# A change to a kernel

A Trainium2 kernel in Tile. Each change is traced through the code before it is run; then its result is given, and at the end why.

## The inputs

From the reference program:

~~~python
D_MODEL = 1024
BATCH = 1
SEQ = 512
DEPTH = 2
HEAD_DIM = 64
GROUP_HEADS = 4
GROUP_WIDTH = GROUP_HEADS * HEAD_DIM
N_GROUPS = 4
D_MIX = N_GROUPS * GROUP_WIDTH
NSA_HEADS = GROUP_HEADS
GDN_HEADS = GROUP_HEADS
MLSTM_HEADS = GROUP_HEADS
CMP_STRIDE = 16
CMP_BLOCK = 2 * CMP_STRIDE
CMP_HIDDEN = 256
SLC_BLOCK = 64
N_SLC = 16
N_LOCAL_SLC = 2
WINDOW = 512
Q_BLOCK = 128
FORCE = 1e6
N_BUCKETS = 32
MAX_DISTANCE = 128
SC_WIDTH = 3
GDN_CONV = 4
GDN_CHUNK = 64
MLSTM_CHUNK = 64
D_FF = 2816
N_SUBLAYERS = 3
EPS = 1e-6
D_IN = sum(s for _, s in IN_LAYOUT)
D_MIX_2 = D_MODEL
D_SGU = D_MIX_2 // 2
SGU_GROUPS = 4
SGU_GROUP_DIM = D_SGU // SGU_GROUPS
CHUNK = 128
D_ATTN = D_MIX_2 - D_SGU
N_HEADS = 4
HEAD_DIM_2 = D_ATTN // N_HEADS // 2
V_HEAD_DIM = 2 * HEAD_DIM_2
ROT_DIM = HEAD_DIM_2 // 4
ROPE_THETA = 500000.0
CONV_WIDTH = 3
D_IN_2 = 2 * D_SGU + 3 * D_ATTN
_first_inputs = second_inputs
_narrow_inputs = second_inputs
_drawn_inputs = setup_inputs
def setup_inputs(seed=0):
    out = dict(first_inputs(seed))
    for name, value in second_inputs(seed + 1).items():
        if name != "x":
            out[name + "_2"] = value
    return out
def setup_inputs(seed=0):
    import zlib
    import numpy as np
    out = dict(_drawn_inputs(seed))
    spreads = {}
    factors = {'q_norm_g': 8.0,
     'k_norm_g': 8.0,
     'gdn_norm_g': 8.0,
     'mlstm_norm_g': 8.0,
     'mix_norm_g': 2.828,
     'lambda_q1_2': 4.917,
     'lambda_k1_2': 3.483}
    for name, (base, spread) in spreads.items():
        noise = np.random.default_rng([zlib.crc32(name.encode()), seed]).standard_normal(out[name].shape)
        drawn = base * np.exp(spread * noise) if base else spread * noise
        out[name] = jnp.asarray(drawn.astype(out[name].dtype))
    for name, factor in factors.items():
        out[name] = (out[name] * factor).astype(out[name].dtype)
    return out
~~~

## The kernel

This version passes the check below. Parts that the changes do not touch are left out, as marked.

~~~python
import math
from contextlib import ExitStack
import numpy as np
import concourse.bass as bass
import concourse.tile as tile
from concourse import mybir
from concourse._compat import with_exitstack
F32 = mybir.dt.float32
R = mybir.dt.float32r
I32 = mybir.dt.int32
AF = mybir.ActivationFunctionType
ALU = mybir.AluOpType
AX = mybir.AxisListType
PSUM = bass.MemoryType.PSUM
L, T, D, F = 2, 512, 1024, 2816
NF = F // 128
HALVES = ((0, 12), (12, 22))
EPS = 1e-6
NEG = -1e30
NT = 55
LNEXP = "natural_log_exp_and_others"
SILU = "silu_and_others"
GELU = "gelu_apprx_tanh_and_others"
LAMBDA_INIT = [0.8 - 0.6 * float(np.exp(-0.3 * l)) for l in range(L)]
def _layout(parts):
    at, n = {}, 0
    for name, w in parts:
        at[name] = (n, w)
        n += w
    return at, n
COLS, NCOLS = _layout([
    ("norm_g", 48), ("ada_b", 144), ("b_in", 56), ("xb", 2), ("alog", 2), ("qn", 2), ("kn", 2),
    ("gdn_g", 2), ("ml_g", 2), ("mix_g", 8), ("sc_w", 12), ("gdn_w", 48), ("pos", 64), ("t5", 4),
    ("attn_n", 16), ("ffn_n", 16), ("fin_n", 8), ("sgu_g", 8), ("subln", 2), ("cw", 264), ("cb", 88),
    ("lam", 8),
])
CONST, NCONST = _layout([
    ("ident", 128), ("ones", 128), ("blk64", 128), ("negT", 128), ("posS", 128), ("m1", 128), ("m2", 128),
    ("m4", 128), ("m8", 128), ("m16", 128), ("m32", 128), ("cneg", 128), ("tril", 128), ("rot", 128),
    ("sgn", 1), ("invf", 1), ("sumq", 32), ("cmask", 128), ("sel", 8),
])
def _constants():
    c = np.zeros((128, NCONST), np.float32)
    def put(name, a):
        s, w = CONST[name]
        c[: a.shape[0], s : s + w] = a.reshape(a.shape[0], w)
    p = np.arange(128)[:, None]
    f = np.arange(128)[None, :]
    same = (p // 64) == (f // 64)
    put("ident", (p == f))
    put("ones", np.ones((128, 128)))
    put("blk64", same)
    put("negT", np.where(same & (f >= p), 0.0, NEG))
    put("posS", np.where(same & (f < p), 0.0, -NEG))
    put("m1", ((p // 2 == f // 2) & (p % 2 == 1) & (f % 2 == 0)))
    for s in (2, 4, 8, 16, 32):
        put(f"m{s}", ((p // (2 * s) == f // (2 * s)) & (f % (2 * s) >= s) & (p % (2 * s) < s)))
# ... lines 58 to 77 left out
    rows = np.arange(128)[:, None]
# ... lines 79 to 81 left out
def _onehot():
    i = np.arange(1024)
    r = 511 - i
    nn = np.maximum(r, 0)
    nf = np.maximum(nn, 1).astype(np.float32)
    large = 16 + (np.log(nf / np.float32(16)) / np.float32(math.log(8.0)) * np.float32(16)).astype(np.int32)
    b = np.where(nn < 16, nn, np.minimum(large, 31))
    o = np.zeros((33, 1024), np.float32)
    o[b, i] = (r >= 0)
    o[32, i] = (r < 0)
    return o
@with_exitstack
def body(ctx: ExitStack, tc: tile.TileContext, a, out, stages=None):
    nc = tc.nc
    V, S, P, PE = nc.vector, nc.scalar, nc.gpsimd, nc.tensor
    if stages is None:
        stages = []
# ... lines 99 to 103 left out
    SETS = {AF.Ln: LNEXP, AF.Exp: LNEXP, AF.Silu: SILU, AF.Sin: SILU, AF.Gelu_apprx_tanh: GELU}
    tab_now = {"set": None, "load": None, "uses": []}
    def after(ins, names):
        for n in names:
            tc.add_manual_dep(ins, n, mybir.DependencyInfo(mybir.DependencyClass.NoSync, mybir.DependencyReason.DATA),
                              reason="act table")
    def act(dst, src, f, **kw):
        s = SETS.get(f)
        if s is not None and s != tab_now["set"]:
            ld = S.preload_act_table_set(s)
            after(ld.ins, tab_now["uses"])
            tab_now.update(set=s, load=ld.ins.name, uses=[])
        r = S.activation(dst, src, f, **kw)
        if s is not None:
            after(r.ins, [tab_now["load"]])
            tab_now["uses"].append(r.ins.name)
        return r
    const = ctx.enter_context(tc.tile_pool(name="const", bufs=1))
    acts = ctx.enter_context(tc.tile_pool(name="acts", bufs=1))
    wraw = ctx.enter_context(tc.tile_pool(name="wraw", bufs=3))
    wsp = ctx.enter_context(tc.tile_pool(name="wsp", bufs=4))
    ps = ctx.enter_context(tc.tile_pool(name="ps", bufs=1, space=PSUM))
    def pt(name="p"):
        return ps.tile([128, 512], F32, name=name, tag="ps", bufs=8)
    def tt(name="t", dt=F32):
        return acts.tile([128, T], dt, name=name, tag="t", bufs=NT)
    x = acts.tile([128, 8, T], F32, name="x")
    nc.sync.dma_start(x[:, 0:4, :], a["x"][:, 0:4, :])
    nc.sync.dma_start(x[:, 4:8, :], a["x"][:, 4:8, :])
    cols = const.tile([128, NCOLS], F32, name="cols")
    nc.sync.dma_start(cols, a["cols"])
    cbc = wraw.tile([128, D], F32, name="cbc", tag="raw")
    nc.sync.dma_start(cbc, a["c"])
    cst = const.tile([128, NCONST], F32, name="cst")
    nc.sync.dma_start(cst, a["const"])
    def K(name):
        s, w = CONST[name]
        return cst[:, s : s + w]
    def C(name, i, n=1):
        s, _ = COLS[name]
        return cols[:, s + i : s + i + n]
    ident = K("ident")
    ones = K("ones")
    blk64 = K("blk64")
    eps = const.tile([128, 1], F32, name="eps")
    V.memset(eps, EPS)
    sel = const.tile([128, 8], R, name="sel")
    S.copy(sel, K("sel"))
    def sel_head(b, h):
        return sel[:, b * 4 + h : b * 4 + h + 1].to_broadcast([128, 128])
    selp = const.tile([128, 4, 2, 64], R, name="selp")
    S.copy(selp, K("sel").rearrange("p (a b) -> p a b", b=2)[:, :, :, None].to_broadcast([128, 4, 2, 64]))
    def sel_pair(b, p):
        return selp[:, 2 * b + p].rearrange("p a b -> p (a b)")
    cond = const.tile([128, D], F32, name="cond")
    act(cond, cbc, AF.Silu)
    mod = const.tile([128, 144], F32, name="mod")
    V.memset(mod, 0.0)
    gcol = const.tile([128, 8], F32, name="gcol")
    scol = const.tile([128, 8], F32, name="scol")
    gate = const.tile([128, 8], F32, name="gate")
    units = []
    def add_w(ap, subs):
        units.append((ap, subs))
    def add_ada(l, i):
        units.append((a["ada"][l, i], ("ada", l, i)))
    ada_l = [0, 0]
    def ada_until(l, n):
        while ada_l[l] < n:
            add_ada(l, ada_l[l])
            ada_l[l] += 1
    def plan_ffn(w13, w2, l, ada=None):
        k = 0
        for k0, k1 in HALVES:
            for f in range(k0, k1):
                add_w(w13[l, f], [(0, 1024), (1024, 1024)])
                if ada and ada_l[ada[0]] < ada[1]:
                    ada_until(ada[0], min(ada[1], ada_l[ada[0]] + ada[2]))
                k += 1
            n = (k1 - k0) // 2 * 128
            for d in range(8):
                add_w(w2[l, d][:, k0 * 128 : k1 * 128], [(0, n), (n, n)])
    need_ada = any(s in ("ffn1", "mix", "ffn2") for s, _ in stages)
    for st, l in stages:
        if st == "ffn1":
            ada_until(l, 8)
            plan_ffn(a["f1w13"], a["f1w2"], l, (l, 36, 1))
        if st == "mix":
            ada_until(l, 24)
            for u in range(14):
                add_w(a["w_in"][l, u], [(0, 1024), (1024, 1024)] if u not in (10, 13) else [(0, 1024)])
                if u == 4:
                    ada_until(l, 36)
# ... lines 197 to 214 left out
    RB = 3
    raws = {}
    state = {"u": 0, "s": 0}
    ready = []
    def load(i):
        if i < len(units):
            n = units[i][0].shape[1]
            t = wraw.tile([128, 2048], F32, name="raw", tag="raw")
            nc.sync.dma_start(t[:, :n], units[i][0])
            raws[i] = t
    def split_one():
        u = state["u"]
        if u >= len(units):
            return False
        subs = units[u][1]
        t = raws[u]
        if subs[0] == "ada":
            _, l, i = subs
            for j in range(2):
                k = l * 72 + 2 * i + j
                V.scalar_tensor_tensor(t[:, j * D : (j + 1) * D], t[:, j * D : (j + 1) * D], 1.0, cond, op0=ALU.mult, op1=ALU.mult,
                                       accum_out=mod[:, k : k + 1])
            done = True
        else:
            o, n = subs[state["s"]]
            w = wsp.tile([128, 2, 1024], R, name="w", tag="w")
            S.copy(w[:, 0, :n], t[:, o : o + n])
            V.tensor_sub(w[:, 1, :n], t[:, o : o + n], w[:, 0, :n].bitcast(F32))
            ready.append(w)
            state["s"] += 1
            done = state["s"] == len(subs)
        if done:
            state["s"] = 0
            state["u"] = u + 1
            del raws[u]
            load(u + RB)
        return True
    def pump(n=2):
        while len(ready) < n:
            if not split_one():
                break
    for i in range(RB):
        load(i)
    def next_w():
        pump(1)
        w = ready.pop(0)
        pump(2)
        return w[:, 0], w[:, 1]
    def mm3(o, w, c, rhs, k, start, stop):
        wh, wl = w
        ah, al = rhs[k]
        c = slice(c * 128, c * 128 + 128)
        PE.matmul(o, wh[:, c], ah, start=start, stop=False)
        PE.matmul(o, wh[:, c], al, start=False, stop=False)
        PE.matmul(o, wl[:, c], ah, start=False, stop=stop)
    def hilo(src, bias=None):
        hi, lo = tt("hi", R), tt("lo", R)
        if bias is None:
            S.copy(hi, src)
            V.tensor_sub(lo, src, hi.bitcast(F32))
        else:
            act(hi, src, AF.Identity, bias=bias)
            V.scalar_tensor_tensor(lo, src, bias, hi.bitcast(F32), op0=ALU.add, op1=ALU.subtract)
        return hi, lo
    sums = {}
    def sum_sq(d):
        if d == 0:
            sums["s"] = tt("ss")
            act(sums["s"], x[:, 0, :], AF.Square)
        else:
            q = tt("sq")
            act(q, x[:, d, :], AF.Square)
            V.tensor_add(sums["s"], sums["s"], q)
    def rstd_of(src_ps, n, dst):
        act(dst, src_ps, AF.Ln, bias=eps, scale=1.0 / n)
        act(dst, dst, AF.Exp, scale=-0.5)
    def x_rstd():
        p = pt()
        PE.matmul(p, ones, sums["s"], start=True, stop=True)
        r = tt("rstd")
        rstd_of(p, D, r)
        return r
    def make_h(gc, sc):
        r = x_rstd()
        h = []
        for d in range(8):
            u = tt("u")
            V.scalar_tensor_tensor(u, x[:, d, :], gc[:, d : d + 1], r, op0=ALU.mult, op1=ALU.mult)
            h.append(hilo(u, None if sc is None else sc[:, d : d + 1]))
        return h
    def adaln(l, s):
        m = mod[:, l * 72 + s * 24 :]
        b = C("ada_b", l * 72 + s * 24, 24)
        V.tensor_add(scol, m[:, 0:8], b[:, 0:8])
        V.scalar_tensor_tensor(gcol, m[:, 8:16], 1.0, b[:, 8:16], op0=ALU.add, op1=ALU.add)
        V.tensor_mul(gcol, gcol, C("norm_g", (l * 3 + s) * 8, 8))
        return make_h(gcol, scol)
    def set_gate(l, s, f):
        V.tensor_add(gate, mod[:, l * 72 + s * 24 + 16 : l * 72 + s * 24 + 24], C("ada_b", l * 72 + s * 24 + 16, 8))
        if f != 1.0:
            V.tensor_scalar(gate, gate, f, None, op0=ALU.mult)
    def x_add(p, d, gated):
        if gated:
            V.scalar_tensor_tensor(x[:, d, :], p, gate[:, d : d + 1], x[:, d, :], op0=ALU.mult, op1=ALU.add)
        else:
            V.tensor_add(x[:, d, :], p, x[:, d, :])
    def ffn(l, sub, gated):
        h = adaln(l, sub) if gated else make_h(C("ffn_n", l * 8, 8), None)
        for hi, (k0, k1) in enumerate(HALVES):
            nk = k1 - k0
            gs = []
            for f in range(k0, k1):
                pr = []
                if f == 0:
                    wa, wb = next_w(), next_w()
                    pr = [pt(), pt()]
                    for k in range(8):
                        mm3(pr[0], wa, k, h, k, k == 0, k == 7)
                        mm3(pr[1], wb, k, h, k, k == 0, k == 7)
                else:
                    for _ in range(2):
                        w = next_w()
                        p = pt()
                        for k in range(8):
                            mm3(p, w, k, h, k, k == 0, k == 7)
                        pr.append(p)
                if gated:
                    s = tt("s")
                    act(s, pr[0], AF.Silu)
                    V.tensor_mul(s, s, pr[1])
                else:
                    c = []
                    for j, p in enumerate(pr):
                        y = tt("cv")
                        m = j * NF + f
                        wc = lambda i: C("cw", (l * 3 + i) * 44 + m)
                        act(y, p, AF.Identity, bias=C("cb", l * 44 + m), scale=wc(2))
                        V.scalar_tensor_tensor(y[:, 1:], p[:, : T - 1], wc(1), y[:, 1:], op0=ALU.mult, op1=ALU.add)
                        V.scalar_tensor_tensor(y[:, 2:], p[:, : T - 2], wc(0), y[:, 2:], op0=ALU.mult, op1=ALU.add)
                        c.append(y)
                    s = tt("s")
                    act(s, c[0], AF.Silu)
                    V.tensor_mul(s, s, c[1])
                gs.append(hilo(s))
            if hi == 0 and gated:
                set_gate(l, sub, 0.5)
            for d in range(8):
                p = pt()
                for j in range(2):
                    w = next_w()
                    for i in range(nk // 2):
                        k = j * (nk // 2) + i
                        mm3(p, w, i, gs, k, k == 0, k == nk - 1)
                x_add(p, d, gated)
                if hi == 1:
                    sum_sq(d)
    def project(h):
        w = next_w()
        p = pt()
        for k in range(8):
            mm3(p, w, k, h, k, k == 0, k == 7)
        return p
    def tok_project(h, n):
        t = [pt() for _ in range(4)]
        for u in range(4):
            wh, wl = next_w()
            for j in range(2):
                k = 2 * u + j
                c = slice(j * n, j * n + n)
                for i in range(4):
                    q = slice(i * 128, i * 128 + 128)
                    PE.matmul(t[i][:, :n], h[k][0][:, q], wh[:, c], start=k == 0, stop=False)
                    PE.matmul(t[i][:, :n], h[k][1][:, q], wh[:, c], start=False, stop=False)
                    PE.matmul(t[i][:, :n], h[k][0][:, q], wl[:, c], start=False, stop=k == 7)
        return t
    def out_project(y, gated):
        for d in range(8):
            w = next_w()
            p = pt()
            for k in range(8):
                mm3(p, w, k, y, k, k == 0, k == 7)
            x_add(p, d, gated)
            sum_sq(d)
    t5 = {}
    def t5_prep():
        tb = const.tile([128, 4, 256], F32, name="tb")
        tcb = const.tile([128, 4, 4, 32], F32, name="tcb")
        P.memset(tcb, NEG)
        with tc.tile_pool(name="t5d", bufs=1, space=bass.MemoryType.DRAM) as dp:
            oh = [tt("oh"), tt("oh")]
            for j in range(2):
                nc.sync.dma_start(oh[j][0:33, :], a["onehot"][:, j * 512 : (j + 1) * 512])
            tab = const.tile([33, 4], F32, name="tab")
            V.memset(tab, NEG)
            V.tensor_copy(tab[0:32, :], C("t5", 0, 4)[0:32, :])
            for h in range(4):
                rep = tt("rep")
                V.tensor_copy(rep[0:33, 0:128], tab[:, h : h + 1].to_broadcast([33, 128]))
                dr = dp.tile([128, 1024], F32, name="dr", bufs=4)
                for j in range(2):
                    rv = tt("rv")
                    p = pt("pt5")
                    PE.matmul(p, rep[0:33, 0:128], oh[j][0:33, :], start=True, stop=True)
                    S.copy(rv, p)
                    nc.sync.dma_start(dr[:, j * 512 : (j + 1) * 512], rv)
                w = [tt("tw"), tt("tw")]
                for j in range(2):
                    nc.sync.dma_start(w[j][:, : (512, 384)[j]],
                                      bass.AP(tensor=dr.tensor, offset=dr.offset + 127 + j * 512,
                                              ap=[[1023, 128], [1, (512, 384)[j]]]))
                V.tensor_scalar(tb[:, h, :], w[0][:, 256:512], w[0][:, 0:1], None, op0=ALU.subtract)
                for i in range(4):
                    if True:
                        c = [415 - 128 * i + 16 * n for n in range(31)]
                        k = sum(v < 512 for v in c)
                        if k:
                            V.tensor_scalar(tcb[:, i, h, 0:k], w[0][:, c[0] : c[k - 1] + 1 : 16], w[0][:, 0:1], None,
                                            op0=ALU.subtract)
                        if k < 31:
                            V.tensor_scalar(tcb[:, i, h, k:31], w[1][:, c[k] - 512 : c[30] - 511 : 16], w[0][:, 0:1],
                                            None, op0=ALU.subtract)
        t5["tb"], t5["tc"] = tb, tcb
    def bcol(c, n):
        return c[:, :, None].to_broadcast([128, c.shape[1], n])
    def bmat(m, n):
        return m[:, None, :].to_broadcast([128, n, m.shape[1]])
    def v4(p):
        return p.rearrange("p (a b) -> p a b", a=4)
    def weave(gens):
        gens = [[g, n] for g, n in gens]
        while gens:
            for e in list(gens):
                for _ in range(e[1]):
                    try:
                        next(e[0])
                    except StopIteration:
                        gens.remove(e)
                        break
    def a2(t):
        return t.rearrange("p (a b) -> p a b", a=2)
    def head_out(src, gcol, mul, y, k0):
        for p in range(2):
            q = tt("hq")
            act(q, src[p], AF.Square)
            pr = pt()
            PE.matmul(pr, blk64, q, start=True, stop=True)
            r = tt("hr")
            rstd_of(pr, 64, r)
            V.scalar_tensor_tensor(r, src[p], gcol, r, op0=ALU.mult, op1=ALU.mult)
            V.tensor_mul(r, r, mul[p])
            y[k0 + p] = hilo(r)
    def pair_out(src, gcols, y, k0):
        pr = pt()
        for p in range(2):
            q = tt("hq")
            act(q, src[p], AF.Square)
            PE.matmul(pr, ones, q, start=p == 0, stop=p == 1)
        r = tt("hr")
        rstd_of(pr, 256, r)
        for p in range(2):
            q = tt("hq")
            V.scalar_tensor_tensor(q, src[p], gcols[:, p : p + 1], r, op0=ALU.mult, op1=ALU.mult)
            y[k0 + p] = hilo(q)
    def mix(l):
        h = adaln(l, 1)
        set_gate(l, 1, 1.0)
        have = {}
        y = [None] * 8
        bi = lambda m: C("b_in", l * 28 + m)
        def conv(dst, src, w, k):
            V.tensor_scalar(dst, src, w(k - 1), None, op0=ALU.mult)
            for i in range(k - 2, -1, -1):
                d = k - 1 - i
                V.scalar_tensor_tensor(dst[:, d:], src[:, : T - d], w(i), dst[:, d:], op0=ALU.mult, op1=ALU.add)
        def proj():
            w = next_w()
            p = pt()
            for k in range(8):
                mm3(p, w, k, h, k, k == 0, k == 7)
                if k == 3:
                    yield
            have["p"] = p
            yield
        def dense():
# ... lines 499 to 548 left out
            kb = const.tile([128, 2], F32, name="kb")
# ... lines 550 to 585 left out
        def rows():
            while "conv" not in have:
                yield
            scal = have["scal"]
            sg = const.tile([128, 4, 16], F32, name="sgate")
            p = pt()
# ... lines 592 to 606 left out
            mc = const.tile([128, 1], F32, name="mc")
# ... lines 608 to 611 left out
            G, B = slice(32, 36), slice(96, 100)
# ... lines 613 to 616 left out
            R4 = const.tile([128, 8], R, name="R4")
            for q in (R1, R2, R3, R4):
                P.memset(q.bitcast(F32), 0.0)
            def put(dst, src, o0, o1):
                S.copy(dst[o0 : o0 + 4, :], src)
                V.tensor_sub(dst[o1 : o1 + 4, :], src, dst[o0 : o0 + 4, :].bitcast(F32))
# ... lines 623 to 638 left out
            mp8 = const.tile([128, 8], F32, name="mp8")
# ... lines 640 to 646 left out
            wo = const.tile([128, 8], F32, name="wo")
# ... lines 648 to 658 left out
            tcol = const.tile([128, 4, 4, 4], F32, name="tcol")
            V.tensor_copy(tcol, p.rearrange("p (i q r) -> p i q r", i=4, q=4)[:, :, :, 0:4])
            gw = const.tile([128, 4, 8], F32, name="gw")
# ... lines 662 to 664 left out
            V.tensor_copy(gw, p[:, 0:32].rearrange("p (a b) -> p a b", a=4))
            have["rows"] = (R1, R2, R3, tcol, gw)
            yield
        def gdn():
            while "rows" not in have:
                yield
            cqkv = have["conv"]
            cq, ck, cv = cqkv[0:2], cqkv[2:4], cqkv[4:6]
            R1, R2, R3, tcol, gw = have["rows"]
            sg = have["sg"]
            for m in range(4):
# ... lines 676 to 683 left out
            def tile_gen(tt_):
# ... lines 685 to 689 left out
                X, DT = tt("gX"), tt("gDT")
                V.tensor_sub(v4(X), v4(p), bcol(tcol[:, tt_, 1, :], 128))
                P.tensor_add(v4(DT), v4(X), bmat(K("negT"), 4))
                act(DT, DT, AF.Exp)
                P.tensor_add(v4(X), v4(X), bmat(K("posS"), 4))
# ... lines 695 to 705 left out
                A, PT = X, DT
# ... lines 707 to 709 left out
                P.tensor_mul(v4(PT), v4(A), bmat(K("m1"), 4))
# ... lines 711 to 735 left out
                be = const.tile([128, 4], F32, name="be", bufs=2)
# ... lines 737 to 816 left out
        def mlstm():
# ... lines 818 to 833 left out
            for tl in range(4):
# ... lines 835 to 839 left out
                X = tt("mX")
                V.tensor_sub(v4(X), v4(p), bcol(tcol[:, tl, 3, :], 128))
                P.tensor_sub(v4(X), v4(X), bmat(K("negT"), 4))
# ... lines 843 to 906 left out
        def nsa():
# ... lines 908 to 911 left out
            gq = const.tile([128, 2], F32, name="gq")
# ... lines 913 to 1001 left out
            mx = const.tile([128, 16], F32, name="mx")
# ... lines 1003 to 1024 left out
            def soft(hd, br):
# ... lines 1026 to 1028 left out
                sm = const.tile([128, 8], F32, name="sm", bufs=2)
# ... lines 1030 to 1044 left out
            def transposed(pp):
                p0, p1, p2 = pt(), pt(), pt()
                dst = [p0, p1, p2[:, 0:256], p2[:, 256:384]]
                for j in range(4):
                    for i in range(j, 4):
                        PE.transpose(dst[j][:, (i - j) * 128 : (i - j) * 128 + 128], pp[i][:, j * 128 : j * 128 + 128],
                                     ident)
                t = [tt("pT") for _ in range(3)]
                S.copy(t[0], p0)
                V.tensor_copy(t[1][:, 0:384], p1[:, 0:384])
                S.copy(t[2][:, 0:384], p2[:, 0:384])
                return [t[0], t[1][:, 0:384], t[2][:, 0:256], t[2][:, 256:384]]
            def av(hd, br, pp, last):
                hs = slice(64 * (hd % 2), 64 * (hd % 2) + 64)
                pT = transposed(pp)
                for j in range(4):
                    PE.matmul(po[hd // 2][hs, j * 128 : 512], vt[j][:, 384 + br * 64 : 448 + br * 64], pT[j], start=False,
                              stop=last and j == 3, skip_group_check=True)
# ... lines 1063 to 1079 left out
            pair_out(ya, C("mix_g", l * 4, 2), y, 0)
        weave([(dense(), 1), (rows(), 1), (gdn(), 1), (mlstm(), 1), (nsa(), 1)])
        for k in range(8):
            assert y[k] is not None
        have.clear()
        out_project(y, True)
    rope = {}
    def rope_prep():
        C_, S_ = tt("ropec"), tt("ropes")
        pi = tt("pos", I32)
        nc.sync.dma_start(pi, a["pos"])
        ang = tt("ang")
        V.tensor_copy(ang, pi)
        V.tensor_scalar(ang, ang, K("invf"), None, op0=ALU.mult)
        magic = 12582912.0
        for dst, off, add in ((S_, 0.0, 0.0), (C_, 0.25, math.pi / 2)):
            k, r = tt("k"), tt("r")
            V.tensor_scalar(k, ang, 1.0 / (2 * math.pi), off, op0=ALU.mult, op1=ALU.add)
            V.tensor_scalar(k, k, magic, None, op0=ALU.add)
            V.tensor_scalar(k, k, magic, None, op0=ALU.subtract)
            c1, c2 = 6.28125, 0.0019350051879882812
            c3 = 2 * math.pi - c1 - c2
            V.scalar_tensor_tensor(r, k, -c1, ang, op0=ALU.mult, op1=ALU.add)
            V.scalar_tensor_tensor(r, k, -c2, r, op0=ALU.mult, op1=ALU.add)
            V.scalar_tensor_tensor(r, k, -c3, r, op0=ALU.mult, op1=ALU.add)
            if add:
                V.tensor_scalar(r, r, add, None, op0=ALU.add)
            V.tensor_scalar(r, r, 3.1415925, -3.1415925, op0=ALU.min, op1=ALU.max)
            act(dst, r, AF.Sin)
        rope["c"], rope["s"] = C_, S_
    def mix2(l):
        h = make_h(C("attn_n", l * 8, 8), None)
        y = [None] * 8
        if not rope:
            rope_prep()
        lamt = const.tile([128, 8], F32, name="lamt")
        V.tensor_mul(lamt[:, 0:2], C("lam", l * 4, 2), C("lam", l * 4 + 2, 2))
# ... lines 1117 to 1119 left out
        V.tensor_sub(lamt[:, 4:5], lamt[:, 3:4], lamt[:, 2:3])
        V.tensor_scalar(lamt[:, 4:5], lamt[:, 4:5], -LAMBDA_INIT[l], None, op0=ALU.add)
        V.tensor_scalar(lamt[:, 5:6], C("subln", l), 1.0 - LAMBDA_INIT[l], None, op0=ALU.mult)
        u, vg = [], []
        for m in range(4):
            p = project(h)
            u.append(tt("gu"))
            act(u[m], p, AF.Gelu_apprx_tanh)
        tp = tok_project(h, 512)
        ssv = const.tile([128, 4, 4], F32, name="ssv")
# ... lines 1130 to 1138 left out
        ws, bs = tt("ws"), tt("bs")
# ... lines 1140 to 1175 left out
        def soft(hd):
            b = [tt("pp") for _ in range(6)]
            pp = [[b[j + 2][:, 384:512], b[j + 4][:, 0:256], b[j + 2][:, 0:384], b[j]] for j in range(2)]
            sm = const.tile([128, 16], F32, name="sm2", bufs=2)
# ... lines 1180 to 1197 left out
        def av(hd, pp):
            p0, p1, p2 = pt(), pt(), pt()
            dst = [p0, p1, p2[:, 0:256], p2[:, 256:384]]
            for j in range(4):
                for i in range(j, 4):
                    PE.transpose(dst[j][:, (i - j) * 128 : (i - j) * 128 + 128], pp[i][:, j * 128 : j * 128 + 128], ident)
            t = [tt("pT") for _ in range(3)]
            S.copy(t[0], p0)
            V.tensor_copy(t[1][:, 0:384], p1[:, 0:384])
            S.copy(t[2][:, 0:384], p2[:, 0:384])
            pT = [t[0], t[1][:, 0:384], t[2][:, 0:256], t[2][:, 256:384]]
            po = pt("po")
            for j in range(4):
                PE.matmul(po[:, j * 128 : 512], va[j][:, hd * 128 : hd * 128 + 128], pT[j], start=j == 0, stop=j == 3,
                          skip_group_check=True)
            q, r = tt("sq"), tt("rr")
            act(q, po, AF.Square)
            pr = pt()
            PE.matmul(pr, ones, q, start=True, stop=True)
            rstd_of(pr, 128, r)
            V.scalar_tensor_tensor(r, po, lamt[:, 5:6], r, op0=ALU.mult, op1=ALU.mult)
            y[4 + hd] = hilo(r)
# ... lines 1220 to 1226 left out
        out_project(y, False)
    for d in range(8):
        sum_sq(d)
    if need_ada:
        pump(2)
    if any(s == "mix" for s, _ in stages):
        t5_prep()
    for st, l in stages:
        if st == "ffn1":
            ffn(l, 0, True)
        if st == "ffn2":
            ffn(l, 2, True)
        if st == "cffn":
            ffn(l, 0, False)
        if st == "mix":
            mix(l)
        if st == "mix2":
            mix2(l)
        if st == "final":
            r = x_rstd()
            for d in range(8):
                u = tt("u")
                V.scalar_tensor_tensor(u, x[:, d, :], C("fin_n", d), r, op0=ALU.mult, op1=ALU.mult)
                nc.sync.dma_start(out[:, d, :], u)
    if stages[-1][0] != "final":
        for d in range(8):
            nc.sync.dma_start(out[:, d, :], x[:, d, :])
def _col(v):
    return np.asarray(v).reshape(-1, 128).T
def _tile_w(w):
    k, m = w.shape
    return w.reshape(k // 128, 128, m // 128, 128).transpose(2, 1, 0, 3)
def _pack(i):
# ... lines 1260 to 1264 left out
    def put(t, r, src):
        idx[t * 128 + r : t * 128 + r + len(src)] = src
# ... lines 1267 to 1298 left out
    def up(w):
        t = _tile_w(w).reshape(2, NF, 128, 1024)
        return t.transpose(1, 2, 0, 3).reshape(NF, 128, 2048)
    def down(w):
        return _tile_w(w).reshape(8, 128, F)
# ... lines 1304 to 1324 left out
    def pc(name, a):
        s, w = COLS[name]
        c[: a.shape[0], s : s + w] = a.reshape(a.shape[0], w)
# ... lines 1328 to 1330 left out
    xb, al = z((128, L), f32), z((128, L), f32)
# ... lines 1332 to 1336 left out
    for n, s in (("qn", "q_norm_g"), ("kn", "k_norm_g"), ("gdn_g", "gdn_norm_g"), ("ml_g", "mlstm_norm_g")):
        pc(n, np.tile(i[s].T, (2, 1)))
# ... lines 1339 to 1341 left out
    pc("pos", np.tile(i["cmp_pos"].transpose(2, 0, 1).reshape(64, 64), (2, 1)))
# ... lines 1343 to 1354 left out
def kernel(**inputs):
# ... lines 1356 to 1360 left out
    for k, v in arrays.items():
        feed[f"in_{k}_dram"] = v
        args[k] = nc.dram_tensor(f"in_{k}_dram", v.shape, mybir.dt.from_np(v.dtype), kind="ExternalInput").ap()
    out = nc.dram_tensor("out_0_dram", (128, 8, T), F32, kind="ExternalOutput").ap()
# ... lines 1365 to 1370 left out
~~~

## The check

Each version is built for the chip and then run in the instruction-level simulator with its race detector on. The run must end, and the outputs must be finite and agree with the reference within bounds. A version can fail by a data race, a semaphore race, a deadlock, NaN or inf, wrong values, a read of memory that it has not written, or a refusal by the build. The simulator fills memory that was never written with NaN and refuses most reads of bytes that still belong to an earlier tile. Tile gives a tile its slot at its first write; tiles of one tag take their slots in the order in which the code first writes them, while other ready work may be reordered; a deadlock over slots is found when the kernel is built.

## Change 1, to the kernel above

~~~diff
--- before.py
+++ after.py
@@ -17,7 +17,11 @@
 HALVES = ((0, 12), (12, 22))
 EPS = 1e-6
 NEG = -1e30
-NT = 55
+NT = 51
+WB = 5
+PD = 3
+FULL = slice(0, T)
+SPLIT = (slice(0, T // 2), slice(T // 2, T))
 LNEXP = "natural_log_exp_and_others"
 SILU = "silu_and_others"
 GELU = "gelu_apprx_tanh_and_others"
@@ -35,7 +39,7 @@
     ("lam", 8),
 ])
 CONST, NCONST = _layout([
-    ("ident", 128), ("ones", 128), ("blk64", 128), ("negT", 128), ("posS", 128), ("m1", 128), ("m2", 128),
+    ("ident", 128), ("blk64", 128), ("negT", 128), ("posS", 128), ("m1", 128), ("m2", 128),
     ("m4", 128), ("m8", 128), ("m16", 128), ("m32", 128), ("cneg", 128), ("tril", 128), ("rot", 128),
     ("sgn", 1), ("invf", 1), ("sumq", 32), ("cmask", 128), ("sel", 8),
 ])
@@ -48,7 +52,6 @@
     f = np.arange(128)[None, :]
     same = (p // 64) == (f // 64)
     put("ident", (p == f))
-    put("ones", np.ones((128, 128)))
     put("blk64", same)
     put("negT", np.where(same & (f >= p), 0.0, NEG))
     put("posS", np.where(same & (f < p), 0.0, -NEG))
@@ -121,21 +124,20 @@
     const = ctx.enter_context(tc.tile_pool(name="const", bufs=1))
     acts = ctx.enter_context(tc.tile_pool(name="acts", bufs=1))
     wraw = ctx.enter_context(tc.tile_pool(name="wraw", bufs=3))
-    wsp = ctx.enter_context(tc.tile_pool(name="wsp", bufs=4))
+    wsp = ctx.enter_context(tc.tile_pool(name="wsp", bufs=WB))
     ps = ctx.enter_context(tc.tile_pool(name="ps", bufs=1, space=PSUM))
     def pt(name="p"):
-        return ps.tile([128, 512], F32, name=name, tag="ps", bufs=8)
+        return ps.tile([128, 512], F32, name=name, tag="ps", bufs=8 - PD)
+    def pd(name="p"):
+        return ps.tile([128, 512], F32, name=name, tag="pd", bufs=PD)
     def tt(name="t", dt=F32):
         return acts.tile([128, T], dt, name=name, tag="t", bufs=NT)
     x = acts.tile([128, 8, T], F32, name="x")
-    nc.sync.dma_start(x[:, 0:4, :], a["x"][:, 0:4, :])
-    nc.sync.dma_start(x[:, 4:8, :], a["x"][:, 4:8, :])
+    cbc = [tt("cbc"), tt("cbc")]
+    for j in range(2):
+        nc.sync.dma_start(cbc[j], a["c"][:, j * T : j * T + T])
     cols = const.tile([128, NCOLS], F32, name="cols")
-    nc.sync.dma_start(cols, a["cols"])
-    cbc = wraw.tile([128, D], F32, name="cbc", tag="raw")
-    nc.sync.dma_start(cbc, a["c"])
     cst = const.tile([128, NCONST], F32, name="cst")
-    nc.sync.dma_start(cst, a["const"])
     def K(name):
         s, w = CONST[name]
         return cst[:, s : s + w]
@@ -143,20 +145,27 @@
         s, _ = COLS[name]
         return cols[:, s + i : s + i + n]
     ident = K("ident")
-    ones = K("ones")
     blk64 = K("blk64")
+    ones = const.tile([128, 128], F32, name="ones")
+    V.memset(ones, 1.0)
     eps = const.tile([128, 1], F32, name="eps")
     V.memset(eps, EPS)
     sel = const.tile([128, 8], R, name="sel")
-    S.copy(sel, K("sel"))
     def sel_head(b, h):
         return sel[:, b * 4 + h : b * 4 + h + 1].to_broadcast([128, 128])
     selp = const.tile([128, 4, 2, 64], R, name="selp")
-    S.copy(selp, K("sel").rearrange("p (a b) -> p a b", b=2)[:, :, :, None].to_broadcast([128, 4, 2, 64]))
+    def load_const():
+        if "const" not in have:
+            have["const"] = True
+            nc.sync.dma_start(cst, a["const"])
+            S.copy(sel, K("sel"))
+            S.copy(selp, K("sel").rearrange("p (a b) -> p a b", b=2)[:, :, :, None].to_broadcast([128, 4, 2, 64]))
     def sel_pair(b, p):
         return selp[:, 2 * b + p].rearrange("p a b -> p (a b)")
     cond = const.tile([128, D], F32, name="cond")
-    act(cond, cbc, AF.Silu)
+    for j in range(2):
+        act(cond[:, j * T : j * T + T], cbc[j], AF.Silu)
+    have = {}
     mod = const.tile([128, 144], F32, name="mod")
     V.memset(mod, 0.0)
     gcol = const.tile([128, 8], F32, name="gcol")
@@ -173,19 +182,27 @@
             add_ada(l, ada_l[l])
             ada_l[l] += 1
     def plan_ffn(w13, w2, l, ada=None):
-        k = 0
+        lead = len(units) == 10 and stages[0][0] == "ffn1"
         for k0, k1 in HALVES:
             for f in range(k0, k1):
-                add_w(w13[l, f], [(0, 1024), (1024, 1024)])
+                if f > 1 or not lead:
+                    add_w(w13[l, f], [(0, 1024), (1024, 1024)])
                 if ada and ada_l[ada[0]] < ada[1]:
                     ada_until(ada[0], min(ada[1], ada_l[ada[0]] + ada[2]))
-                k += 1
             n = (k1 - k0) // 2 * 128
             for d in range(8):
                 add_w(w2[l, d][:, k0 * 128 : k1 * 128], [(0, n), (n, n)])
-    need_ada = any(s in ("ffn1", "mix", "ffn2") for s, _ in stages)
+                if ada and k0 and d < 6 and ada_l[ada[0]] < ada[1]:
+                    ada_until(ada[0], ada_l[ada[0]] + 1)
     for st, l in stages:
         if st == "ffn1":
+            if stages[0] == (st, l):
+                for j in range(4):
+                    add_ada(l, j)
+                    add_ada(l, 4 + j)
+                    if j < 2:
+                        add_w(a["f1w13"][l, j], [(0, 1024), (1024, 1024)])
+                ada_l[l] = 8
             ada_until(l, 8)
             plan_ffn(a["f1w13"], a["f1w2"], l, (l, 36, 1))
         if st == "mix":
@@ -253,20 +270,25 @@
         while len(ready) < n:
             if not split_one():
                 break
-    for i in range(RB):
+    for i in range(2):
         load(i)
-    def next_w():
+    for j in range(4):
+        nc.sync.dma_start(x[:, 2 * j : 2 * j + 2, :], a["x"][:, 2 * j : 2 * j + 2, :])
+    nc.sync.dma_start(cols, a["cols"])
+    for i in range(2, RB):
+        load(i)
+    def next_w(held=1):
         pump(1)
         w = ready.pop(0)
-        pump(2)
+        pump(min(2, WB - held))
         return w[:, 0], w[:, 1]
-    def mm3(o, w, c, rhs, k, start, stop):
+    def mm3(o, w, c, rhs, k, start, stop, sl=FULL):
         wh, wl = w
         ah, al = rhs[k]
         c = slice(c * 128, c * 128 + 128)
-        PE.matmul(o, wh[:, c], ah, start=start, stop=False)
-        PE.matmul(o, wh[:, c], al, start=False, stop=False)
-        PE.matmul(o, wl[:, c], ah, start=False, stop=stop)
+        PE.matmul(o[:, sl], wh[:, c], ah[:, sl], start=start, stop=False)
+        PE.matmul(o[:, sl], wh[:, c], al[:, sl], start=False, stop=False)
+        PE.matmul(o[:, sl], wl[:, c], ah[:, sl], start=False, stop=stop)
     def hilo(src, bias=None):
         hi, lo = tt("hi", R), tt("lo", R)
         if bias is None:
@@ -277,64 +299,143 @@
             V.scalar_tensor_tensor(lo, src, bias, hi.bitcast(F32), op0=ALU.add, op1=ALU.subtract)
         return hi, lo
     sums = {}
-    def sum_sq(d):
+    def sum_sq(d, sl=FULL):
         if d == 0:
             sums["s"] = tt("ss")
             act(sums["s"], x[:, 0, :], AF.Square)
         else:
             q = tt("sq")
-            act(q, x[:, d, :], AF.Square)
-            V.tensor_add(sums["s"], sums["s"], q)
+            act(q[:, sl], x[:, d, sl], AF.Square)
+            V.tensor_add(sums["s"][:, sl], sums["s"][:, sl], q[:, sl])
     def rstd_of(src_ps, n, dst):
         act(dst, src_ps, AF.Ln, bias=eps, scale=1.0 / n)
         act(dst, dst, AF.Exp, scale=-0.5)
-    def x_rstd():
+    def x_rstd(sl):
         p = pt()
-        PE.matmul(p, ones, sums["s"], start=True, stop=True)
+        PE.matmul(p[:, sl], ones, sums["s"][:, sl], start=True, stop=True)
         r = tt("rstd")
-        rstd_of(p, D, r)
+        rstd_of(p[:, sl], D, r[:, sl])
         return r
-    def make_h(gc, sc):
-        r = x_rstd()
-        h = []
-        for d in range(8):
-            u = tt("u")
-            V.scalar_tensor_tensor(u, x[:, d, :], gc[:, d : d + 1], r, op0=ALU.mult, op1=ALU.mult)
-            h.append(hilo(u, None if sc is None else sc[:, d : d + 1]))
-        return h
-    def adaln(l, s):
+    def scale_shift(l, s, c=slice(0, 8)):
         m = mod[:, l * 72 + s * 24 :]
         b = C("ada_b", l * 72 + s * 24, 24)
-        V.tensor_add(scol, m[:, 0:8], b[:, 0:8])
-        V.scalar_tensor_tensor(gcol, m[:, 8:16], 1.0, b[:, 8:16], op0=ALU.add, op1=ALU.add)
-        V.tensor_mul(gcol, gcol, C("norm_g", (l * 3 + s) * 8, 8))
-        return make_h(gcol, scol)
+        c2 = slice(c.start + 8, c.stop + 8)
+        V.tensor_add(scol[:, c], m[:, c], b[:, c])
+        V.scalar_tensor_tensor(gcol[:, c], m[:, c2], 1.0, b[:, c2], op0=ALU.add, op1=ALU.add)
+        V.tensor_mul(gcol[:, c], gcol[:, c], C("norm_g", (l * 3 + s) * 8, 8)[:, c])
+    def norm_begin(st, l):
+        nm = {"h": [(tt("hi", R), tt("lo", R)) for _ in range(0 if st in ("final", "raw") else 8)], "sc": None}
+        s = {"ffn1": 0, "mix": 1, "ffn2": 2}.get(st)
+        if s is not None:
+            scale_shift(l, s)
+            nm["gc"], nm["sc"] = gcol, scol
+        else:
+            nm["gc"] = None if st == "raw" else C("fin_n", 0, 8) if st == "final" else C("attn_n" if st == "mix2" else "ffn_n", l * 8, 8)
+        return nm
+    def h_part(nm, r, k, u, sl):
+        V.scalar_tensor_tensor(u, x[:, k, sl], nm["gc"][:, k : k + 1], r[:, sl], op0=ALU.mult, op1=ALU.mult)
+        hi, lo = nm["h"][k]
+        if nm["sc"] is None:
+            S.copy(hi[:, sl], u)
+            V.tensor_sub(lo[:, sl], u, hi[:, sl].bitcast(F32))
+        else:
+            b = nm["sc"][:, k : k + 1]
+            act(hi[:, sl], u, AF.Identity, bias=b)
+            V.scalar_tensor_tensor(lo[:, sl], u, b, hi[:, sl].bitcast(F32), op0=ALU.add, op1=ALU.subtract)
+    def norm_part(nm, sl):
+        r = x_rstd(sl) if nm["gc"] is not None else None
+        if not nm["h"]:
+            for k in range(8):
+                if r is not None:
+                    V.scalar_tensor_tensor(x[:, k, sl], x[:, k, sl], nm["gc"][:, k : k + 1], r[:, sl], op0=ALU.mult, op1=ALU.mult)
+                if k % 2:
+                    nc.sync.dma_start(out[:, k - 1 : k + 1, sl], x[:, k - 1 : k + 1, sl])
+            return
+        for k in range(8):
+            if k % 2 == 0:
+                u = tt("u")
+            h_part(nm, r, k, u[:, SPLIT[k % 2]], sl)
+    def first_norm(st, l):
+        for d in range(8):
+            sum_sq(d)
+        if st != "ffn1":
+            pump(2)
+            nm = norm_begin(st, l)
+            for sl in SPLIT:
+                norm_part(nm, sl)
+            return nm["h"]
+        r = x_rstd(FULL)
+        nm = {"h": [], "gc": gcol, "sc": scol}
+        for j in range(4):
+            while state["u"] < (2, 5, 8, 10)[j]:
+                split_one()
+            scale_shift(l, 0, slice(2 * j, 2 * j + 2))
+            for k in (2 * j, 2 * j + 1):
+                nm["h"].append((tt("hi", R), tt("lo", R)))
+                h_part(nm, r, k, tt("u"), FULL)
+        return nm["h"]
     def set_gate(l, s, f):
         V.tensor_add(gate, mod[:, l * 72 + s * 24 + 16 : l * 72 + s * 24 + 24], C("ada_b", l * 72 + s * 24 + 16, 8))
         if f != 1.0:
             V.tensor_scalar(gate, gate, f, None, op0=ALU.mult)
-    def x_add(p, d, gated):
+    def x_add(p, d, gated, sl=FULL):
         if gated:
-            V.scalar_tensor_tensor(x[:, d, :], p, gate[:, d : d + 1], x[:, d, :], op0=ALU.mult, op1=ALU.add)
+            V.scalar_tensor_tensor(x[:, d, sl], p[:, sl], gate[:, d : d + 1], x[:, d, sl], op0=ALU.mult, op1=ALU.add)
         else:
-            V.tensor_add(x[:, d, :], p, x[:, d, :])
-    def ffn(l, sub, gated):
-        h = adaln(l, sub) if gated else make_h(C("ffn_n", l * 8, 8), None)
+            V.tensor_add(x[:, d, sl], p[:, sl], x[:, d, sl])
+    def out_phase(nw, nk, rhs, gated, nxt):
+        def mms(p, ws, sl):
+            for j, w in enumerate(ws):
+                for i in range(nk // nw):
+                    k = j * (nk // nw) + i
+                    mm3(p, w, i, rhs, k, k == 0, k == nk - 1, sl)
+        for d in range(8 if nxt is None else 6):
+            p = pd()
+            mms(p, [next_w(j + 1) for j in range(nw)], FULL)
+            x_add(p, d, gated)
+            if nxt is not None:
+                sum_sq(d)
+        if nxt is None:
+            return None
+        ws = [[next_w(d * nw + j + 1) for j in range(nw)] for d in range(2)]
+        p = [pd(), pd()]
+        nm = norm_begin(*nxt)
+        for sl in SPLIT:
+            for d in range(2):
+                mms(p[d], ws[d], sl)
+                x_add(p[d], 6 + d, gated, sl)
+                sum_sq(6 + d, sl)
+            norm_part(nm, sl)
+        return nm["h"]
+    def two(h):
+        w = [next_w(1), next_w(2)]
+        p = [pd(), pd()]
+        for sl in SPLIT:
+            for k in range(8):
+                for j in range(2):
+                    mm3(p[j], w[j], k, h, k, k == 0, k == 7, sl)
+        return p
+    def ffn(l, sub, gated, h, nxt, first, hook):
         for hi, (k0, k1) in enumerate(HALVES):
             nk = k1 - k0
             gs = []
+            early = []
             for f in range(k0, k1):
-                pr = []
-                if f == 0:
-                    wa, wb = next_w(), next_w()
-                    pr = [pt(), pt()]
+                if first and f == 0:
+                    ws = [next_w(j + 1) for j in range(4)]
+                    early = [pt() for _ in range(4)]
                     for k in range(8):
-                        mm3(pr[0], wa, k, h, k, k == 0, k == 7)
-                        mm3(pr[1], wb, k, h, k, k == 0, k == 7)
+                        for j in range(4):
+                            mm3(early[j], ws[j], k, h, k, k == 0, k == 7)
+                if early:
+                    pr, early = early[:2], early[2:]
+                elif f == 0:
+                    pr = two(h)
                 else:
+                    pr = []
                     for _ in range(2):
                         w = next_w()
-                        p = pt()
+                        p = pd()
                         for k in range(8):
                             mm3(p, w, k, h, k, k == 0, k == 7)
                         pr.append(p)
@@ -356,21 +457,17 @@
                     act(s, c[0], AF.Silu)
                     V.tensor_mul(s, s, c[1])
                 gs.append(hilo(s))
-            if hi == 0 and gated:
-                set_gate(l, sub, 0.5)
-            for d in range(8):
-                p = pt()
-                for j in range(2):
-                    w = next_w()
-                    for i in range(nk // 2):
-                        k = j * (nk // 2) + i
-                        mm3(p, w, i, gs, k, k == 0, k == nk - 1)
-                x_add(p, d, gated)
-                if hi == 1:
-                    sum_sq(d)
+            if hi == 0:
+                if gated:
+                    set_gate(l, sub, 0.5)
+                out_phase(2, nk, gs, gated, None)
+                hook()
+            else:
+                h = None
+                return out_phase(2, nk, gs, gated, nxt)
     def project(h):
         w = next_w()
-        p = pt()
+        p = pd()
         for k in range(8):
             mm3(p, w, k, h, k, k == 0, k == 7)
         return p
@@ -387,14 +484,6 @@
                     PE.matmul(t[i][:, :n], h[k][1][:, q], wh[:, c], start=False, stop=False)
                     PE.matmul(t[i][:, :n], h[k][0][:, q], wl[:, c], start=False, stop=k == 7)
         return t
-    def out_project(y, gated):
-        for d in range(8):
-            w = next_w()
-            p = pt()
-            for k in range(8):
-                mm3(p, w, k, y, k, k == 0, k == 7)
-            x_add(p, d, gated)
-            sum_sq(d)
     t5 = {}
     def t5_prep():
         tb = const.tile([128, 4, 256], F32, name="tb")
@@ -475,10 +564,10 @@
             q = tt("hq")
             V.scalar_tensor_tensor(q, src[p], gcols[:, p : p + 1], r, op0=ALU.mult, op1=ALU.mult)
             y[k0 + p] = hilo(q)
-    def mix(l):
-        h = adaln(l, 1)
+    def mix(l, h, nxt):
         set_gate(l, 1, 1.0)
         have = {}
+        pre = two(h)
         y = [None] * 8
         bi = lambda m: C("b_in", l * 28 + m)
         def conv(dst, src, w, k):
@@ -487,8 +576,12 @@
                 d = k - 1 - i
                 V.scalar_tensor_tensor(dst[:, d:], src[:, : T - d], w(i), dst[:, d:], op0=ALU.mult, op1=ALU.add)
         def proj():
+            if pre:
+                have["p"] = pre.pop(0)
+                yield
+                return
             w = next_w()
-            p = pt()
+            p = pd()
             for k in range(8):
                 mm3(p, w, k, h, k, k == 0, k == 7)
                 if k == 3:
@@ -584,7 +677,7 @@
             pair_out(yb, C("mix_g", l * 4 + 2, 2), y, 2)
             yield
         def rows():
-            while "conv" not in have:
+            while "scal" not in have:
                 yield
             scal = have["scal"]
             sg = const.tile([128, 4, 16], F32, name="sgate")
@@ -666,7 +759,7 @@
             have["rows"] = (R1, R2, R3, tcol, gw)
             yield
         def gdn():
-            while "rows" not in have:
+            while "rows" not in have or "conv" not in have:
                 yield
             cqkv = have["conv"]
             cq, ck, cv = cqkv[0:2], cqkv[2:4], cqkv[4:6]
@@ -1082,7 +1175,8 @@
         for k in range(8):
             assert y[k] is not None
         have.clear()
-        out_project(y, True)
+        h = None
+        return out_phase(1, 8, y, True, nxt)
     rope = {}
     def rope_prep():
         C_, S_ = tt("ropec"), tt("ropes")
@@ -1107,8 +1201,8 @@
             V.tensor_scalar(r, r, 3.1415925, -3.1415925, op0=ALU.min, op1=ALU.max)
             act(dst, r, AF.Sin)
         rope["c"], rope["s"] = C_, S_
-    def mix2(l):
-        h = make_h(C("attn_n", l * 8, 8), None)
+    def mix2(l, h, nxt):
+        pre = two(h)
         y = [None] * 8
         if not rope:
             rope_prep()
@@ -1122,7 +1216,7 @@
         V.tensor_scalar(lamt[:, 5:6], C("subln", l), 1.0 - LAMBDA_INIT[l], None, op0=ALU.mult)
         u, vg = [], []
         for m in range(4):
-            p = project(h)
+            p = pre.pop(0) if pre else project(h)
             u.append(tt("gu"))
             act(u[m], p, AF.Gelu_apprx_tanh)
         tp = tok_project(h, 512)
@@ -1224,33 +1318,33 @@
                 av(*prev)
             prev = (hd, pp)
         av(*prev)
-        out_project(y, False)
-    for d in range(8):
-        sum_sq(d)
-    if need_ada:
-        pump(2)
-    if any(s == "mix" for s, _ in stages):
-        t5_prep()
-    for st, l in stages:
+        return out_phase(1, 8, y, False, nxt)
+    fm, fl = stages[0]
+    lead = fm == "ffn1"
+    h = first_norm(fm, fl)
+    if not lead:
+        load_const()
+    def hook(i):
+        if i == 0 and lead:
+            load_const()
+        if (i == 0 and lead or i < 0 and not lead) and any(s == "mix" for s, _ in stages):
+            t5_prep()
+        if i + 1 < len(stages) and stages[i + 1][0] == "mix2" and not rope:
+            rope_prep()
+    hook(-1)
+    for i, (st, l) in enumerate(stages):
+        nxt = stages[i + 1] if i + 1 < len(stages) else ("raw", 0)
+        hk = lambda i=i: hook(i)
         if st == "ffn1":
-            ffn(l, 0, True)
+            h = ffn(l, 0, True, h, nxt, lead and i == 0, hk)
         if st == "ffn2":
-            ffn(l, 2, True)
+            h = ffn(l, 2, True, h, nxt, False, hk)
         if st == "cffn":
-            ffn(l, 0, False)
+            h = ffn(l, 0, False, h, nxt, False, hk)
         if st == "mix":
-            mix(l)
+            h = mix(l, h, nxt)
         if st == "mix2":
-            mix2(l)
-        if st == "final":
-            r = x_rstd()
-            for d in range(8):
-                u = tt("u")
-                V.scalar_tensor_tensor(u, x[:, d, :], C("fin_n", d), r, op0=ALU.mult, op1=ALU.mult)
-                nc.sync.dma_start(out[:, d, :], u)
-    if stages[-1][0] != "final":
-        for d in range(8):
-            nc.sync.dma_start(out[:, d, :], x[:, d, :])
+            h = mix2(l, h, nxt)
 def _col(v):
     return np.asarray(v).reshape(-1, 128).T
 def _tile_w(w):
~~~

### Trace

1. Hunks in order.
 - Constants: `NT` goes 55 to 51, `WB = 5`, `PD = 3`, and `SPLIT` gives two 256-column halves. `ones` leaves CONST and becomes a memset tile.
 - Pools: `wsp` gets 5 slots. PSUM becomes tag `ps` with 5 banks and tag `pd` with 3.
 - Prologue: `cbc` moves to two `t` tiles. The loads of `x`, `cols` and `cst` move later, and `load_const` writes `sel` and `selp`.
 - Plan: the lead ffn1 interleaves ada units with w13[0] and w13[1]. Six ada units may follow w2 pieces of the second half.
 - `next_w(held)`, and `mm3`, `sum_sq` and `x_add` take `sl`.
 - `make_h`/`adaln` become `norm_begin`, `norm_part` and `first_norm`. `out_project` becomes `out_phase`; `two` is new.
 - ffn, mix and mix2 take `h` and `nxt`. `rows` waits on `scal`; `gdn` waits on both keys. `t5_prep` and `rope_prep` move to hooks.

2. Space. A `w` tile is 2·1024·4 = 8192 bytes per partition, so `wsp` grows by 8192. A `t` tile is 2048 bytes, so `acts` shrinks by 4·2048 = 8192. `cst` loses 512 bytes and `ones` adds 512. The net is zero. PSUM is 5 + 3 = 8 banks of one 2 KiB tile each, all eight that the Trainium skill gives per partition.

3. Is the lead unit order right? The units are 0 ada0, 1 ada4, 2 w0, 3 ada1, 4 ada5, 5 w1, 6 ada2, 7 ada6, 8 ada3, 9 ada7. Ada unit i fills mod columns 2i and 2i+1.
 - j=0 runs until u=2: columns 0, 1, 8, 9, exactly what `scale_shift(l, 0, slice(0, 2))` reads.
 - j=1 stops at 5: columns 2, 3, 10, 11.
 - j=2 stops at 8 and j=3 at 10, which give columns 4 to 7 and 12 to 15.
 The count of ten equals `len(units) == 10`, so f=0 and f=1 are not added twice. `ready` then holds w0a, w0b, w1a, w1b, the order that `early` consumes.

4. Do five `w` slots suffice? In the lead step four are ready. After `next_w(1)` three remain and after `next_w(2)` two remain.
 - `next_w(3)` pops, leaving one, and pumps to min(2, 2) = 2: ada8, ada9 and w13[2]a are split; 3 + 2 = 5.
 - `next_w(4)` pops to one and pumps to 1: 4 + 1 = 5.
 `out_phase` with nw = 2 reaches the same 5 at d=7. Ordinary d holds 2 + 2. Older pieces have only earlier readers, so they drain.

5. `norm_begin(*nxt)` now runs inside the previous stage. Is `mod` filled for the next one?
 - ffn1 to mix reads columns 24 to 39, units 12 to 19. The lead plan adds one ada per f from 8, reaching 20 at f=11 in the first half.
 - The remaining ones reach 30 after f=21 and 36 after d=5. These lie before w2[6], so they are split before its pieces are popped.
 - ffn2 to the next layer's ffn1 would be the hard case if the ffn2 plan, which is left out, placed none of the next layer's ada units: `ada_until(l, 8)` would then place eight units after w2[7]. At d=6 and 7, ready is [6a, 6b]. The first two pops fetch 7a and 7b. `next_w(3)` pops 7a and pumps to 2, and to get a second piece it would then have to pass all eight ada units before w13[0]a. That is before `norm_begin`.
 - With nw=1, `next_w(1)` pops piece 6 and pumps past whatever lies after 7. The columns are accumulated in code order first.

6. Half-width accumulation. In `two`, half 0 runs k=0..7 and stops, then half 1 starts in the same bank. The Trainium skill says `first_mm` clears bits over the whole bank, not data. Group 0 is already finished, so its sums stay. The j interleave uses different banks. In `out_phase`, `x_add` on half 0 reads a bank that TensorE writes next for half 1; Tile orders same-bank accesses of two engines, so this costs time only.

7. Norm by halves. `sum_sq(0)` is always full because d=0 lies in the first six. Halves of d=6 and 7 add into `sums["s"][:, sl]` before `norm_part(nm, sl)`. `u[:, SPLIT[k % 2]]` is 256 wide, matching `x[:, k, sl]` and `r[:, sl]`. Both halves of each hi/lo tile are written before a full-width use, and `two` reads the halves in the same order. `gcol` and `scol` are rewritten only after older readers in code order. `gate` is set later, at mix start or after the f loop of the first ffn half, after the previous `x_add`.

8. Moved reads. `cond` is written from `cbc` before any ada split. `cols` is loaded before `first_norm`. `cst` is first needed by mix or rope; with a lead, `hook(0)` calls `load_const` in the first ffn1, before `t5_prep` and mix. `ones` is memset. `load_const` uses the outer `have`; mix makes its own. `rope_prep` in a hook runs after `load_const`, as `load_const` is the first line of hook 0.

9. Final. When `nxt` is final, x is scaled in place per half and each pair is sent; later halves touch other columns. The old final stage has no branch left, so nothing is written twice. The `raw` path sends x unscaled with `gc` None.

10. Tag `pd`: `two` holds 2; in mix2 `pre` is drained before `project`; in mix `proj` drains `pre` first. Ffn takes two per f and drains them by `hilo`. `out_phase` holds 2 at the end. Three suffice in the printed uses.

11. Tag `ps` with 5: `early` takes 4 after `x_rstd` is read. `tok_project` takes 4. `transposed` takes 3, and in nsa `po` keeps two accumulators, so 5 at that moment. Does another generator hold a `ps` tile across a yield then? gdn, mlstm, rows and parts of nsa are left out; the count cannot be formed. In mix2.av the three transpose tiles are copied before `po` and `pr` are taken, so the printed part fits.

12. Tag `t` with 51: ffn first half has h 16 + gs 24 = 40 plus a few temporaries. Second out phase has gs 20 + new h 16 + sums, rstd, u, sq, about 42; the old h has no reader left. The t5 hook has h 16 plus roughly six. Mix's out phase has y 16 + h 16. Inside the weave the peak is left out, and `rows` starting earlier may lengthen lifetimes; this cannot be summed.

13. `rows` needs `scal` and reads `have["scal"]` after its wait; `gdn` now also waits for `conv`, which it reads. What mlstm reads is left out.

14. Weighing. All printed data paths close, including the hardest, `mod` before `norm_begin`, closed by `pump(min(2, WB - held))` at held 3 if eight ada units follow w2[7]. The remaining risk is a slot deadlock in the weave, with five `ps` banks or 51 `t` slots, which no printed line shows to occur. The forecast is that the version passes.

Verdict before the run: it passes the check (chance of passing: 76 in 100).

### Result

The version passed the check.

## Why change 1 passed

A near version read memory that it had not written, or went out of bounds:

~~~text
RuntimeError: Attempt to read data for sbuf tensor w_1386 (id: 172) accessed memory that's potentially conflicting with
  - w_1020 (line 258, id: 145)
~~~

From that version to this one:

~~~diff
--- before.py
+++ after.py
@@ -183,12 +183,11 @@
             ada_l[l] += 1
     def plan_ffn(w13, w2, l, ada=None):
-        k = 0
+        lead = len(units) == 10 and stages[0][0] == "ffn1"
         for k0, k1 in HALVES:
             for f in range(k0, k1):
-                if f > 1 or len(units) != 10 or stages[0][0] != "ffn1":
+                if f > 1 or not lead:
                     add_w(w13[l, f], [(0, 1024), (1024, 1024)])
                 if ada and ada_l[ada[0]] < ada[1]:
                     ada_until(ada[0], min(ada[1], ada_l[ada[0]] + ada[2]))
-                k += 1
             n = (k1 - k0) // 2 * 128
             for d in range(8):
~~~

The piece stream is positional: `next_w` pops whatever was planned next, so one extra unit shifts every later consumer. The lead branch already plans w13[0] and w13[1] among ten units, and `plan_ffn` must leave both out.

Inside its loop `units` grows. At f=0 the w13 unit is skipped, but `ada_until` appends ada unit 8, making the length 11. The near version tested `len(units) != 10` anew at f=1, found it true and planned w13[1] again. The passing version fixes the answer before the loop with `lead = len(units) == 10 and stages[0][0] == "ffn1"`, so f=1 is skipped as well.

With the duplicate, each consumer from f=2 gets the previous unit. In the first half d=0 gets w13[11], and f=12 gets w2[7]. That piece was written only in `w[:, 0, :n]` and `w[:, 1, :n]` with n = 768, while `mm3` with c = 6 reads columns 768 to 895. Those bytes still belong to an earlier tile of tag `w`, which fits the message naming `w_1386` against `w_1020`. That f=12 is the reported read is likely; the message does not name the matmul. The deciding rule comes from the code (planned order must equal popped order); the refusal comes from the message.

On a chip. No chip run of this version is shown, and a pass in the simulator leaves that open.

The trace in hindsight. The forecast was right. Step 3 decided the stream order, quoting `len(units) == 10`, but only matched the count with ten. It did not say that `ada_until` lengthens `units` between f=0 and f=1, so that the test must be taken before the loop. Step 14 named `mod` before `norm_begin`, closed by `pump(min(2, WB - held))`, as the hardest data path, not that line. The slot doubts of steps 11 and 12 (five `ps` banks, 51 `t` slots in the weave) rested on left-out generators; the pass settles them for the build. Steps 5 and 13 also touched left-out planning lines and mlstm.

To carry over. When a plan list feeds a consumer that pops by position, and a condition on the list's length guards an append inside a loop that also grows the list, run the first two trips and check that the condition is fixed before the loop.
